# A change to a kernel

A Trainium2 kernel in Tile. Each change is traced through the code before it is run; then its result is given, and at the end why.

## The inputs

From the reference program:

~~~python
D_MODEL = 1024
BATCH = 1
SEQ = 512
DEPTH = 2
EXPAND = 2
D_INNER = EXPAND * D_MODEL
D_POOL = D_INNER // 2
D_SB = D_INNER - D_POOL
POOL_WINDOWS = (2, 4, 8, 16)
N_POOL_GROUPS = len(POOL_WINDOWS)
POOL_GROUP = D_POOL // N_POOL_GROUPS
SB_HEAD_DIM = 64
SB_HEADS = D_SB // SB_HEAD_DIM
SB_BLOCK = 128
CONV_WIDTH = 3
D_CONV = D_INNER
D_IN_EVEN = D_POOL + 3 * D_SB + D_INNER
D_IN_ODD = 3 * D_CONV + D_INNER
N_EVEN = (DEPTH + 1) // 2
N_ODD = DEPTH // 2
EPS = 1e-6
kernel_name = "hybrid_pool_stickbreak_shortconv_adaln"
_drawn_inputs = setup_inputs
def setup_inputs(seed: int = 0) -> dict:
    key = jax.random.key(seed)
    ks = jax.random.split(key, 16)
    f32 = jnp.float32
    D = D_MODEL
    nrm = lambda k, shp, sc: jax.random.normal(k, shp, f32) * sc
    return {
        "x": nrm(ks[0], (BATCH, SEQ, D), 1.0),
        "c": nrm(ks[1], (BATCH, D), 1.0),
        "norm_g": 1.0 + nrm(ks[2], (DEPTH, D), 0.02),
        "ada_w": nrm(ks[3], (DEPTH, D, 3 * D), 0.1 * D ** -0.5),
        "ada_b": nrm(ks[4], (DEPTH, 3 * D), 0.01),
        "even_w_in": nrm(ks[5], (N_EVEN, D, D_IN_EVEN), D ** -0.5),
        "pool_w": nrm(ks[6], (N_EVEN, N_POOL_GROUPS, POOL_GROUP, POOL_GROUP), POOL_GROUP ** -0.5),
        "pool_scale": 1.0 + nrm(ks[7], (N_EVEN, D_POOL), 0.02),
        "even_w_out": nrm(ks[8], (N_EVEN, D_INNER, D), D_INNER ** -0.5),
        "odd_w_in": nrm(ks[9], (N_ODD, D, D_IN_ODD), D ** -0.5),
        "conv_w": nrm(ks[10], (N_ODD, CONV_WIDTH, D_CONV), CONV_WIDTH ** -0.5),
        "conv_b": nrm(ks[11], (N_ODD, D_CONV), 0.01),
        "odd_w_out": nrm(ks[12], (N_ODD, D_INNER, D), D_INNER ** -0.5),
        "final_g": 1.0 + nrm(ks[13], (D,), 0.02),
    }
def setup_inputs(seed=0):
    import zlib
    import numpy as np
    out = dict(_drawn_inputs(seed))
    spreads = {}
    factors = {'ada_b': 2.971, 'pool_scale': 19.607, 'conv_b': 25.831, 'final_g': 7.533}
    for name, (base, spread) in spreads.items():
        noise = np.random.default_rng([zlib.crc32(name.encode()), seed]).standard_normal(out[name].shape)
        drawn = base * np.exp(spread * noise) if base else spread * noise
        out[name] = __import__('jax').numpy.asarray(drawn.astype(out[name].dtype))
    for name, factor in factors.items():
        out[name] = (out[name] * factor).astype(out[name].dtype)
    return out
~~~

## The kernel

This version passes the check below. Lines that stand in the diff are not repeated here, as marked.

~~~python
from contextlib import ExitStack
import concourse.bass as bass
import concourse.tile as tile
from concourse import mybir
from concourse.masks import make_identity
F32 = mybir.dt.float32
F32R = mybir.dt.float32r
AF = mybir.ActivationFunctionType
ALU = mybir.AluOpType
PSUM = bass.MemoryType.PSUM
PE = mybir.EngineType.PE
P = 128
S = 512
D = 1024
KT = D // P
EPS = 1e-6
WINDOWS = (2, 4, 8, 16)
PAD = 16
C_G = 0
C_B = 16
C_PS = 64
C_CW = 72
C_CB = 120
C_FG = 136
C_INV = 144
N_CST = 208
class Trunk:
    def __init__(self, ctx, tc, io):
        self.tc, self.nc, self.io = tc, tc.nc, io
        pool = lambda name, bufs, **kw: ctx.enter_context(tc.tile_pool(name=name, bufs=bufs, **kw))
        self.c1 = pool("c1", 1)
        self.wp = pool("wp", 2)
        self.yp = pool("yp", 9)
        self.ap = pool("ap", 1)
        self.tp = pool("tp", 2)
        self.pm = pool("pm", 3, space=PSUM)
        self.pz = pool("pz", 5, space=PSUM)
        self.units = []
        self.loaded = 0
        self.split_done = 0
# ... lines 41 to 83 stand in the diff
        if part == 1:
            nc.vector.scalar_tensor_tensor(
                col, col, 1.0, self.cst[:, C_G + layer * 8 + kt : C_G + layer * 8 + kt + 1], ALU.add, ALU.mult
# ... lines 87 to 119 stand in the diff
            self.hl[kt][:, sl], t[:, :n], m, self.hh[kt][:, sl].bitcast(F32), ALU.add, ALU.subtract
        )
    def mm3(self, ps, wh, wl, xh, xl, first, last):
        mm = self.nc.tensor.matmul
        mm(ps, wh, xh, start=first, stop=False)
        mm(ps, wh, xl, start=False, stop=False)
        mm(ps, wl, xh, start=False, stop=last)
    def mtile(self):
        wh, wl = self.next_unit()
        ps = self.pm.tile([P, S], F32, tag="m", name="m")
        for k in range(KT):
            c = slice(k * P, (k + 1) * P)
            self.mm3(ps, wh[:, c], wl[:, c], self.hh[k], self.hl[k], k == 0, k == KT - 1)
        return ps
    def ytile(self):
        return (
            self.yp.tile([P, S], F32R, tag="yh", name="yh"),
            self.yp.tile([P, S], F32R, tag="yl", name="yl"),
        )
    def silu_ps(self, ps, tag):
        sg = self.t512(tag)
# ... lines 141 to 157 stand in the diff
        ap = self.ap
        if which == "q":
            qe = ap.tile([P, S], F32R, tag="qe", name="qe")
            qo = ap.tile([P, S], F32R, tag="qo", name="qo")
            nc.scalar.copy(out=qe[lo_half], in_=ps[lo_half])
            nc.scalar.copy(out=qo[hi_half], in_=ps[hi_half])
            nc.vector.tensor_tensor(out=qe[hi_half], in0=ps[lo_half], in1=qe[lo_half].bitcast(F32), op=ALU.subtract)
            nc.vector.tensor_tensor(out=qo[lo_half], in0=ps[hi_half], in1=qo[hi_half].bitcast(F32), op=ALU.subtract)
            self.q = (qe, qo)
        else:
            ks = []
            for own, oth, s in ((lo_half, hi_half, "e"), (hi_half, lo_half, "o")):
                kh = ap.tile([P, S], F32R, tag="kh" + s, name="kh" + s)
                kl = ap.tile([P, S], F32R, tag="kl" + s, name="kl" + s)
                nc.scalar.copy(out=kh[own], in_=ps[own])
                nc.scalar.copy(out=kh[oth], in_=ps[own])
                nc.vector.tensor_tensor(out=kl[own], in0=ps[own], in1=kh[own].bitcast(F32), op=ALU.subtract)
                nc.vector.tensor_tensor(out=kl[oth], in0=ps[own], in1=kh[own].bitcast(F32), op=ALU.subtract)
                ks.append((kh, kl))
            self.k = ks
    ZOFF = {3: 0, 2: 512, 0: 896, 1: 1024}
    TOFF = {0: 0, 1: 512, 3: 896, 2: 1024}
    def attn_z(self, par):
        nc = self.nc
        q = self.q[par]
        kh, kl = self.k[par]
        sw = self.ap.tile([P, 1280], F32, tag="s", name="s", bufs=2)
        fw = self.ap.tile([P, 1281], F32, tag="f", name="f", bufs=2)
        nc.gpsimd.memset(fw[:, 1280:1281], 1.0)
        for blocks in ((3,), (2, 0), (1,)):
            ps = self.pz.tile([P, S], F32, tag="z", name="z")
            o0 = self.ZOFF[blocks[0]]
            for i in blocks:
                n = (i + 1) * P
                o = self.ZOFF[i] - o0
                qs = q[:, i * P : (i + 1) * P]
                nc.tensor.matmul(ps[:, o : o + n], qs, kh[:, :n], start=True, stop=False)
                nc.tensor.matmul(ps[:, o : o + n], qs, kl[:, :n], start=False, stop=True)
            w = sum((i + 1) * P for i in blocks)
            nc.scalar.activation(fw[:, o0 : o0 + w], ps[:, :w], AF.Sigmoid, scale=-0.125)
            nc.scalar.activation(sw[:, o0 : o0 + w], ps[:, :w], AF.Sigmoid, scale=0.125)
            for i in blocks:
                n = (i + 1) * P
                o = self.ZOFF[i]
                d = slice(o + i * P, o + n)
                for t, fill in ((fw, 1.0), (sw, 0.0)):
                    nc.gpsimd.affine_select(
                        out=t[:, d], in_=t[:, d], pattern=[[-1, P]], compare_op=ALU.is_gt,
                        fill=fill, base=0, channel_multiplier=1,
                    )
                r = fw[:, o : o + n][:, ::-1]
                nc.vector.tensor_tensor_scan(r, r, r, 1.0, ALU.mult, ALU.bypass)
        nc.vector.tensor_tensor(out=sw, in0=sw, in1=fw[:, 1:1281], op=ALU.mult)
        return sw
    def attn_t(self, sw):
        nc = self.nc
        ah = self.ap.tile([P, 1280], F32R, tag="ah", name="ah")
        al = self.ap.tile([P, 1280], F32R, tag="al", name="al")
        for cols in ((0,), (1, 3), (2,)):
            ps = self.pz.tile([P, S], F32, tag="z", name="z")
            o0 = self.TOFF[cols[0]]
            for kb in cols:
                for i in range(kb, 4):
                    so = self.ZOFF[i] + kb * P
                    do = self.TOFF[kb] + (i - kb) * P - o0
                    nc.tensor.transpose(ps[:, do : do + P], sw[:, so : so + P], self.ident)
            w = sum((4 - kb) * P for kb in cols)
            self.hilo(ah[:, o0 : o0 + w], al[:, o0 : o0 + w], ps[:, :w])
        return ah, al
    def attn_av(self, head, a):
        vs = self.vs
        ps = self.pm.tile([P, S], F32, tag="m", name="av")
        c = (head % 8) * P
        for n, t in enumerate(a):
            for kb in range(4):
                o = self.TOFF[kb]
                w = (4 - kb) * P
                self.nc.tensor.matmul(
                    ps[:, kb * P :], vs[:, kb, c : c + P], t[:, o : o + w],
                    start=(n == 0 and kb == 0), stop=(n == 1 and kb == 3),
                )
        return ps
    def av_post(self, par, ps, yt):
        nc = self.nc
        own = slice(0, 64) if par == 0 else slice(64, 128)
        oth = slice(64, 128) if par == 0 else slice(0, 64)
        nc.scalar.copy(out=yt[own], in_=ps[oth])
        nc.vector.tensor_tensor(out=yt[own], in0=ps[own], in1=yt[own], op=ALU.add)
    def v_post(self, ps, tb):
        nc = self.nc
        d = self.vs[:, tb].rearrange("p (g c) -> p g c", c=256)
        sp = ps.rearrange("p (g c) -> p g c", c=128)
        nc.scalar.copy(out=d[:, :, 0:64], in_=sp[:, :, 0:64])
        nc.scalar.copy(out=d[:, :, 192:256], in_=sp[:, :, 64:128])
        nc.vector.tensor_tensor(
            out=d[:, :, 64:128], in0=sp[:, :, 0:64], in1=d[:, :, 0:64].bitcast(F32), op=ALU.subtract
        )
        nc.vector.tensor_tensor(
            out=d[:, :, 128:192], in0=sp[:, :, 64:128], in1=d[:, :, 192:256].bitcast(F32), op=ALU.subtract
        )
    def pool_u(self, ps, j):
        nc = self.nc
        w = WINDOWS[j // 2]
        N = S + PAD
        u = self.t512("u", N, 1)
        nc.gpsimd.memset(u[:, :PAD], 0.0)
        nc.scalar.copy(out=u[:, PAD:], in_=ps)
        s, sh, n = u, 1, 0
        while sh < w:
            nx = self.t512("u%d" % (n % 2), N, 1)
            lo = 2 * sh - 1
            nc.gpsimd.tensor_tensor(out=nx[:, lo:], in0=s[:, lo:], in1=s[:, lo - sh : N - sh], op=ALU.add)
            s, sh, n = nx, sh * 2, n + 1
        p = self.t512("t2")
        nc.vector.scalar_tensor_tensor(p, s[:, PAD:], 1.0 / w, u[:, PAD:], ALU.mult, ALU.subtract)
        inv = self.cst[:, C_INV : C_INV + w]
        nc.vector.tensor_tensor(out=s[:, PAD : PAD + w], in0=s[:, PAD : PAD + w], in1=inv, op=ALU.mult)
        nc.vector.tensor_tensor(out=p[:, :w], in0=s[:, PAD : PAD + w], in1=u[:, PAD : PAD + w], op=ALU.subtract)
        h, l = self.ytile()
        self.hilo(h, l, p)
        return h, l
# ... lines 279 to 287 stand in the diff
            t = self.t512("t")
            j = 2 * g + m
            nc.vector.scalar_tensor_tensor(
                t, ps, self.cst[:, C_PS + j : C_PS + j + 1], sgs[m], ALU.mult, ALU.mult
            )
            y = self.ytile()
# ... lines 294 to 373 stand in the diff
                self.mm3v(pv[tb], self.hh[k][:, c], self.hl[k][:, c], wh[:, :512], wl[:, :512], f, l)
            for i in range(3):
                c = slice(512 + i * P, 512 + (i + 1) * P)
                self.mm3(pq[i], wh[:, c], wl[:, c], self.hh[k], self.hl[k], f, l)
        self.qk_post(pq[0], "q")
        self.qk_post(pq[1], "k")
# ... lines 380 to 386 stand in the diff
            st["a"] = self.attn_t(st.pop(("s", p, par)))
        def av(p, par):
            if par == 0:
                st["yt"] = self.t512("yt", bufs=1)
            aps = self.attn_av(2 * p + par, st["a"])
            self.av_post(par, aps, st["yt"])
            if par == 1:
                t = self.t512("t")
                nc.vector.tensor_tensor(out=t, in0=st["yt"], in1=sga.pop(p), op=ALU.mult)
                ya[p] = self.ytile()
# ... lines 397 to 440 stand in the diff
                        wc = slice(kk * 512, (kk + 1) * 512)
                        for tb in range(4):
                            c = slice(tb * P, (tb + 1) * P)
                            self.mm3v(
                                pv[tb], self.hh[k][:, c], self.hl[k][:, c], wh[:, wc], wl[:, wc], k == 0, k == KT - 1
                            )
# ... lines 447 to 481 stand in the diff
            acc = self.t512("t2")
            wc = lambda i: self.cst[:, C_CW + i * 16 + j : C_CW + i * 16 + j + 1]
            nc.vector.tensor_scalar(
                acc, cu[:, PAD:], wc(2), self.cst[:, C_CB + j : C_CB + j + 1], ALU.mult, ALU.add
            )
# ... lines 487 to 515 stand in the diff
    col = lambda a, n: a.reshape(n, P).T
    mt = lambda w, n: w.reshape(KT, P, n, P).transpose(2, 1, 0, 3).reshape(n, P, KT * P)
    a = {}
    a["x"] = f("x")[0].T.reshape(KT, P, S)
    a["c"] = f("c")
    a["ada"] = f("ada_w").transpose(0, 2, 1).reshape(2, 24, P, D)
    w0 = f("even_w_in")[0]
    v = w0[:, 3072:4096]
    sel = np.concatenate([w0[:, :3072], w0[:, 4096:]], axis=1)
    a["w0m"] = mt(sel, 40)
    a["w0s"] = np.concatenate(
        [v[:, :512], w0[:, 1024:1152], w0[:, 2048:2176], w0[:, 5120:5248]], axis=1
    ).reshape(KT, P, 896)
# ... lines 529 to 535 stand in the diff
    a["w1o"] = wo(f("odd_w_out")[0]).reshape(8, P, 2, 1024).transpose(0, 2, 1, 3)
    inv = np.broadcast_to((1.0 / np.arange(1, 17)).astype(np.float32), (P, 16))
    pad = np.zeros((P, N_CST - C_INV - 16), np.float32)
    a["cst"] = np.concatenate(
        [
            col(f("norm_g"), 16), col(f("ada_b"), 48), col(f("pool_scale"), 8), col(f("conv_w"), 48),
            col(f("conv_b"), 16), col(f("final_g"), 8), inv, pad,
        ],
        axis=1,
    )
    return {k: np.ascontiguousarray(t) for k, t in a.items()}
def kernel(**inputs):
# ... lines 548 to 564 stand in the diff
~~~

## The check

Each version is built for the chip and then run in the instruction-level simulator with its race detector on. The run must end, and the outputs must be finite and agree with the reference within bounds. A version can fail by a data race, a semaphore race, a deadlock, NaN or inf, wrong values, a read of memory that it has not written, or a refusal by the build. The simulator fills memory that was never written with NaN and refuses most reads of bytes that still belong to an earlier tile. Tile gives a tile its slot at its first write; tiles of one tag take their slots in the order in which the code first writes them, while other ready work may be reordered; a deadlock over slots is found when the kernel is built. The race detector takes semaphore waits and drains, with what follows from them, as order. Queue order serves between TensorE's matmuls and transposes, except in the row-tile case below; on another engine it does not order a compute instruction's write after an earlier compute instruction's read, whatever the distance. It also counts as data races, when nothing orders them, two engines on one PSUM bank and 32-partition quadrant, reads included; two matmuls from different row tiles of one tiling mode into one bank and quadrant; and two Pool instructions in which different Q7 cores both read or both write the same 16 partitions, the cores being counted from each operand's start partition. A wait on an engine's compute instruction covers its earlier compute instructions. Most reads of SBUF or PSUM bytes last written under another tensor's name are refused, padding included.

## Change 1, to the kernel above

~~~diff
--- before.py
+++ after.py
@@ -41,43 +41,48 @@
         self.used = 0
     def t512(self, tag, n=S, bufs=2):
         return self.tp.tile([P, n], F32, tag=tag, name=tag, bufs=bufs)
-    def hilo(self, hi, lo, src, bias=None):
+    def hilo(self, hi, lo, src, eng=None):
         self.nc.scalar.copy(out=hi, in_=src)
-        self.nc.vector.tensor_tensor(out=lo, in0=src, in1=hi.bitcast(F32), op=ALU.subtract)
-    def add_unit(self, src, cols):
-        self.units.append([src, cols, None, None, None])
+        (eng or self.nc.vector).tensor_tensor(out=lo, in0=src, in1=hi.bitcast(F32), op=ALU.subtract)
+    def add_unit(self, src, cols=1024, lo_eng=None):
+        self.units.append(dict(src=src, cols=cols, lo_eng=lo_eng, dst=None))
         return len(self.units) - 1
     def load_upto(self, n):
         while self.loaded < min(n, len(self.units)):
             u = self.units[self.loaded]
-            raw = self.wp.tile([P, 1024], F32, tag="raw", name="raw", bufs=3)
-            self.nc.sync.dma_start(raw[:, : u[1]], u[0])
-            u[2] = raw
+            u["raw"] = self.wp.tile([P, 1024], F32, tag="raw", name="raw", bufs=3)
+            self.nc.sync.dma_start(u["raw"][:, : u["cols"]], u["src"])
             self.loaded += 1
     def split_upto(self, n):
         while self.split_done < min(n, len(self.units)):
             self.load_upto(self.split_done + 1)
             u = self.units[self.split_done]
-            hi = self.wp.tile([P, 1024], F32R, tag="whi", name="whi")
-            lo = self.wp.tile([P, 1024], F32R, tag="wlo", name="wlo")
-            c = u[1]
-            self.hilo(hi[:, :c], lo[:, :c], u[2][:, :c])
-            u[3], u[4] = hi, lo
+            c = u["cols"]
+            if u["dst"] is None:
+                hi = self.wp.tile([P, 1024], F32R, tag="whi", name="whi", bufs=3)
+                lo = self.wp.tile([P, 1024], F32R, tag="wlo", name="wlo", bufs=3)
+            else:
+                hi, lo = u["dst"]
+            with self.tc.high_priority(offset=200):
+                self.hilo(hi[:, :c], lo[:, :c], u["raw"][:, :c], u["lo_eng"])
+            u["w"] = (hi, lo)
             self.split_done += 1
-    def next_unit(self):
+    def next_unit(self, ahead=2):
         i = self.used
         self.split_upto(i + 1)
         self.load_upto(i + 3)
-        self.split_upto(i + 2)
+        self.split_upto(i + 1 + ahead)
+        self.load_upto(i + 4)
         self.used += 1
-        return self.units[i][3], self.units[i][4]
-    def ada_tile(self, layer, part, kt):
-        nc = self.nc
-        j = part * KT + kt
-        raw = self.wp.tile([P, 1024], F32, tag="raw", name="araw", bufs=3)
-        nc.sync.dma_start(raw, self.io["ada"][layer, j])
-        col = self.ada[:, layer * 24 + j : layer * 24 + j + 1]
-        b = C_B + layer * 24 + j
+        return self.units[i]["w"]
+    def ada_load(self, layer, part, kt):
+        raw = self.wp.tile([P, 1024], F32, tag="araw", name="araw", bufs=3)
+        self.nc.sync.dma_start(raw, self.io["ada"][layer, part * KT + kt])
+        return raw
+    def ada_dot(self, layer, part, kt, raw):
+        nc = self.nc
+        col = self.adacol(layer, part, kt)
+        b = C_B + layer * 24 + part * KT + kt
         nc.vector.tensor_tensor_reduce(
             raw, raw, self.cbc, 1.0, self.cst[:, b : b + 1], ALU.mult, ALU.add, col
         )
@@ -87,33 +92,41 @@
             )
         elif part == 2:
             nc.vector.tensor_scalar_add(col, col, 1.0)
+    def ada_next(self, n):
+        for _ in range(min(n, len(self.ada_rest))):
+            a = self.ada_rest.pop(0)
+            self.ada_dot(*a, self.ada_load(*a))
     def adacol(self, layer, part, kt):
         i = layer * 24 + part * KT + kt
         return self.ada[:, i : i + 1]
-    def sumsq(self, ps, kt, sl, first, last):
+    def square(self, kt, sl, out=None):
+        sq = self.t512("t") if out is None else out
         n = sl.stop - sl.start
-        sq = self.t512("t")
         self.nc.scalar.activation(sq[:, :n], self.x[kt][:, sl], AF.Square)
-        self.nc.tensor.matmul(ps[:, :n], self.ones, sq[:, :n], start=first, stop=last)
-    def rstd(self, ps, n):
-        nc = self.nc
-        v = self.t512("t")
-        nc.vector.tensor_scalar(v[:, :n], ps[:, :n], 1.0 / D, EPS, ALU.mult, ALU.add)
-        r = self.t512("t2")
-        nc.vector.reciprocal(r[:, :n], v[:, :n])
-        s = self.t512("rstd", bufs=1)
-        nc.scalar.activation(s[:, :n], r[:, :n], AF.Sqrt)
-        nc.vector.scalar_tensor_tensor(r[:, :n], s[:, :n], -0.5, s[:, :n], ALU.mult, ALU.mult)
-        nc.vector.tensor_tensor(out=r[:, :n], in0=r[:, :n], in1=v[:, :n], op=ALU.mult)
-        nc.vector.scalar_tensor_tensor(s[:, :n], r[:, :n], 1.5, s[:, :n], ALU.add, ALU.mult)
-        return s
+        return sq
+    def colsum(self, ps, t, first, last):
+        self.nc.tensor.matmul(ps, self.ones, t, start=first, stop=last)
+    def rstd(self, ps, sl):
+        nc = self.nc
+        n = sl.stop - sl.start
+        y = self.rs[:, sl]
+        nc.scalar.activation(y, ps, AF.Abs_reciprocal_sqrt, bias=self.eps, scale=1.0 / D)
+        v = self.t512("t")[:, :n]
+        nc.vector.tensor_scalar(v, ps, 1.0 / D, EPS, ALU.mult, ALU.add)
+        r = self.t512("t2")[:, :n]
+        nc.vector.scalar_tensor_tensor(r, y, -0.5, y, ALU.mult, ALU.mult)
+        nc.vector.tensor_tensor(out=r, in0=r, in1=v, op=ALU.mult)
+        nc.vector.scalar_tensor_tensor(y, r, 1.5, y, ALU.add, ALU.mult)
+        return y
+    def preload_rsqrt(self, after):
+        self.nc.scalar.activation(self.junk, after, AF.Abs_reciprocal_sqrt, bias=self.eps, scale=0.0)
     def make_h(self, layer, kt, rstd, sl):
         nc = self.nc
         n = sl.stop - sl.start
         t = self.t512("t")
         m = self.adacol(layer, 0, kt)
         nc.vector.scalar_tensor_tensor(
-            t[:, :n], self.x[kt][:, sl], self.adacol(layer, 1, kt), rstd[:, :n], ALU.mult, ALU.mult
+            t[:, :n], self.x[kt][:, sl], self.adacol(layer, 1, kt), rstd, ALU.mult, ALU.mult
         )
         nc.scalar.activation(self.hh[kt][:, sl], t[:, :n], AF.Identity, bias=m)
         nc.vector.scalar_tensor_tensor(
@@ -141,17 +154,82 @@
         self.nc.scalar.activation(sg, ps, AF.Sigmoid)
         self.nc.vector.tensor_tensor(out=sg, in0=sg, in1=ps, op=ALU.mult)
         return sg
-    def outproj(self, layer, ys, mts):
-        for mt in mts:
-            wh, wl = self.next_unit()
-            ps = self.pm.tile([P, S], F32, tag="m", name="m")
-            n = len(ys)
-            for k, (yh, yl) in enumerate(ys):
-                c = slice(k * P, (k + 1) * P)
-                self.mm3(ps, wh[:, c], wl[:, c], yh, yl, k == 0, k == n - 1)
-            self.nc.vector.scalar_tensor_tensor(
-                self.x[mt], ps, self.adacol(layer, 2, mt), self.x[mt], ALU.mult, ALU.add
-            )
+    def out_mm(self, ps, w, ys, ks, sl=slice(0, S), n=8):
+        wh, wl = w
+        for k in ks:
+            c = slice(k * P, (k + 1) * P)
+            yh, yl = ys[k]
+            self.mm3(ps[:, sl], wh[:, c], wl[:, c], yh[:, sl], yl[:, sl], k == 0, k == n - 1)
+    def x_add(self, layer, mt, ps, sl=slice(0, S)):
+        x = self.x[mt][:, sl]
+        self.nc.vector.scalar_tensor_tensor(x, ps[:, sl], self.adacol(layer, 2, mt), x, ALU.mult, ALU.add)
+    def mbank(self):
+        return self.pm.tile([P, S], F32, tag="m", name="m")
+    def zbank(self):
+        return self.pz.tile([P, S], F32, tag="z", name="zb")
+    def outproj(self, layer, ys, hook=None):
+        for mt in range(8):
+            w = self.next_unit()
+            ps = self.mbank()
+            self.out_mm(ps, w, ys, range(8))
+            self.x_add(layer, mt, ps)
+            if hook:
+                hook(mt)
+    def outproj_norm(self, layer, ys, late=None):
+        acc = []
+        full, ha, hb = slice(0, S), slice(0, 256), slice(256, S)
+        def post(mt, ps):
+            self.x_add(layer, mt, ps)
+            if mt == 0:
+                acc.append(self.square(mt, full, self.t512("yt", bufs=1)))
+            else:
+                sq = self.square(mt, full)
+                self.nc.vector.tensor_tensor(out=acc[0], in0=acc[0], in1=sq, op=ALU.add)
+        first = 0
+        if late:
+            w0, w1 = self.next_unit(), self.next_unit(1)
+            p0, p1 = self.mbank(), self.mbank()
+            self.out_mm(p0, w0, ys, range(7))
+            late(0)
+            self.out_mm(p1, w1, ys, range(7))
+            late(1)
+            self.out_mm(p0, w0, ys, (7,))
+            post(0, p0)
+            self.out_mm(p1, w1, ys, (7,))
+            post(1, p1)
+            first = 2
+        for mt in range(first, 6):
+            w = self.next_unit()
+            ps = self.mbank()
+            self.out_mm(ps, w, ys, range(8))
+            post(mt, ps)
+        w6, w7 = self.next_unit(), self.next_unit()
+        p6, p7 = self.mbank(), self.mbank()
+        self.out_mm(p6, w6, ys, range(8), ha)
+        self.x_add(layer, 6, p6, ha)
+        s6 = self.square(6, ha)
+        self.out_mm(p7, w7, ys, range(8), ha)
+        self.x_add(layer, 7, p7, ha)
+        s7 = self.square(7, ha)
+        sa = self.zbank()[:, :256]
+        self.out_mm(p6, w6, ys, range(5), hb)
+        self.colsum(sa, acc[0][:, ha], True, False)
+        self.colsum(sa, s6[:, :256], False, False)
+        self.colsum(sa, s7[:, :256], False, True)
+        self.out_mm(p6, w6, ys, range(5, 8), hb)
+        ra = self.rstd(sa, ha)
+        self.x_add(layer, 6, p6, hb)
+        s6b = self.square(6, hb)
+        self.out_mm(p7, w7, ys, range(8), hb)
+        self.x_add(layer, 7, p7, hb)
+        s7b = self.square(7, hb)
+        def second():
+            sb = self.zbank()[:, :256]
+            self.colsum(sb, acc[0][:, hb], True, False)
+            self.colsum(sb, s6b[:, :256], False, False)
+            self.colsum(sb, s7b[:, :256], False, True)
+            return self.rstd(sb, hb)
+        return ra, second
     def qk_post(self, ps, which):
         nc = self.nc
         lo_half, hi_half = slice(0, 64), slice(64, 128)
@@ -279,9 +357,9 @@
     def pool_group(self, g, ps_in, sgs):
         nc = self.nc
         ys = []
-        wh, wl = self.pw
+        wh, wl = self.next_unit()
         for m in range(2):
-            ps = self.pm.tile([P, S], F32, tag="m", name="m")
+            ps = self.mbank()
             for k in range(2):
                 c = slice(k * 256 + m * P, k * 256 + (m + 1) * P)
                 self.mm3(ps, wh[:, c], wl[:, c], ps_in[k][0], ps_in[k][1], k == 0, k == 1)
@@ -294,80 +372,98 @@
             self.hilo(y[0], y[1], t)
             ys.append(y)
         return ys
-    def load_pw(self, g):
-        raw = self.wp.tile([P, 1024], F32, tag="raw", name="praw", bufs=3)
-        self.nc.sync.dma_start(raw[:, :512], self.io["pw"][g])
-        h = self.tp.tile([P, 512], F32R, tag="pwh", name="pwh", bufs=1)
-        l = self.tp.tile([P, 512], F32R, tag="pwl", name="pwl", bufs=1)
-        self.hilo(h, l, raw[:, :512])
-        self.pw = (h, l)
     def run(self):
         nc, io, tc = self.nc, self.io, self.tc
         c1 = self.c1
-        self.cbc = c1.tile([P, D], F32, name="cbc")
-        nc.sync.dma_start(self.cbc, io["c"].broadcast_to([P, D]))
+        crow = self.wp.tile([P, 1024], F32, tag="araw", name="crow", bufs=3)[0:1]
+        nc.sync.dma_start(crow, io["c"])
         self.x = [c1.tile([P, S], F32, name="x%d" % k) for k in range(KT)]
         for k in range(KT):
             nc.sync.dma_start(self.x[k], io["x"][k])
-        self.cst = c1.tile([P, N_CST], F32, name="cst")
-        nc.sync.dma_start(self.cst, io["cst"])
         self.ident = c1.tile([P, P], F32, name="ident")
         make_identity(nc, self.ident)
         self.ones = c1.tile([P, P], F32, name="ones")
         nc.vector.memset(self.ones, 1.0)
+        self.eps = c1.tile([P, 1], F32, name="eps")
+        nc.vector.memset(self.eps, EPS)
+        self.rs = c1.tile([P, S], F32, name="rs")
+        self.junk = c1.tile([P, 1], F32, name="junk")
+        self.cst = c1.tile([P, N_CST], F32, name="cst")
+        self.cbc = c1.tile([P, D], F32, name="cbc")
         self.ada = c1.tile([P, 48], F32, name="ada_cols")
         self.hh = [c1.tile([P, S], F32R, name="hh%d" % k) for k in range(KT)]
         self.hl = [c1.tile([P, S], F32R, name="hl%d" % k) for k in range(KT)]
-        sg = self.wp.tile([P, 1024], F32, tag="raw", name="csg", bufs=3)
-        nc.scalar.activation(sg, self.cbc, AF.Sigmoid)
-        nc.vector.tensor_tensor(out=self.cbc, in0=self.cbc, in1=sg, op=ALU.mult)
         with tc.manual_schedule(engines={PE}):
+            for i in range(2):
+                cs = slice(i * 512, (i + 1) * 512)
+                pc = self.zbank()
+                nc.tensor.matmul(pc, self.ones[0:1, :], crow[:, cs], start=True, stop=True)
+                nc.scalar.activation(self.cbc[:, cs], pc, AF.Sigmoid)
+                nc.vector.tensor_tensor(out=self.cbc[:, cs], in0=self.cbc[:, cs], in1=pc, op=ALU.mult)
+            self.preload_rsqrt(self.cbc[:, 1023:1024])
             self.layer0()
             self.layer1()
-            self.final()
+    POOLS = (6, 7, 4, 5, 2, 3, 0, 1)
     def plan_l0(self):
         io = self.io
         for k in range(KT):
-            self.add_unit(io["w0s"][k], 896)
+            self.add_unit(io["w0s"][k], 896, self.nc.gpsimd)
         self.seq = []
-        U, Q, K, GP, GA = 0, 8, 16, 24, 32
+        base = {"u": 0, "q": 8, "k": 16, "gp": 24, "ga": 32}
         def m(kind, j):
             self.seq.append((kind, j))
-            base = {"u": U, "q": Q, "k": K, "gp": GP, "ga": GA}[kind]
-            self.add_unit(io["w0m"][base + j], 1024)
+            self.add_unit(io["w0m"][base[kind] + j])
+        def pg(g):
+            self.seq.append(("pg", g))
+            self.add_unit(io["pw"][g], 512)
         for p in range(8):
             if p:
-                m("q", p), m("k", p), m("ga", p)
-            m("u", p), m("gp", p)
+                m("q", p), m("k", p)
+                if p % 2 == 0:
+                    pg(self.POOLS[p - 1] // 2)
+                m("ga", p)
+            m("u", self.POOLS[p]), m("gp", self.POOLS[p])
             if p == 4:
                 self.seq.append(("v", 1))
                 for i in range(4):
-                    self.add_unit(io["w0v"][i], 1024)
+                    self.add_unit(io["w0v"][i])
                 self.seq.append(("out", 0))
                 for mt in range(8):
-                    self.add_unit(io["w0o"][mt, 0], 1024)
+                    self.add_unit(io["w0o"][mt, 0])
+        pg(0)
         self.seq.append(("out", 1))
         for mt in range(8):
-            self.add_unit(io["w0o"][mt, 1], 1024)
+            self.add_unit(io["w0o"][mt, 1])
     def layer0(self):
         nc, io = self.nc, self.io
         self.plan_l0()
+        self.plan_l1()
         full = slice(0, S)
-        ps = self.pm.tile([P, S], F32, tag="m", name="ss")
+        ps = self.zbank()
         for k in range(KT):
-            self.sumsq(ps, k, full, k == 0, k == KT - 1)
-        self.ada_tile(0, 0, 0)
-        self.ada_tile(0, 1, 0)
-        rstd = self.rstd(ps, S)
+            sq = self.square(k, full)
+            if k in (0, 2, 4):
+                prev = sq
+                continue
+            if k in (1, 3, 5):
+                nc.vector.tensor_tensor(out=sq, in0=sq, in1=prev, op=ALU.add)
+            self.colsum(ps, sq, k == 1, k == KT - 1)
+        todo = [(0, part, k) for k in range(KT) for part in (0, 1)]
+        raws = [self.ada_load(*todo[i]) for i in range(2)]
+        nc.sync.dma_start(self.cst, io["cst"])
+        rstd = self.rstd(ps, full)
         self.vs = self.ap.tile([P, 4, 1024], F32R, tag="vs", name="vs")
-        pv = [self.pz.tile([P, S], F32, tag="z", name="pv") for _ in range(4)]
-        pq = [self.pm.tile([P, S], F32, tag="m", name="pq") for _ in range(3)]
+        pv = [self.zbank() for _ in range(4)]
+        pq = [self.mbank() for _ in range(3)]
         for k in range(KT):
-            if k + 1 < KT:
-                self.ada_tile(0, 0, k + 1)
-                self.ada_tile(0, 1, k + 1)
+            self.split_upto(k + 1)
+            for part in (0, 1):
+                i = 2 * k + part
+                self.ada_dot(*todo[i], raws[i])
+                if i + 2 < 2 * KT:
+                    raws.append(self.ada_load(*todo[i + 2]))
             self.make_h(0, k, rstd, full)
-            wh, wl = self.next_unit()
+            wh, wl = self.next_unit(1)
             f, l = k == 0, k == KT - 1
             for tb in range(4):
                 c = slice(tb * P, (tb + 1) * P)
@@ -380,7 +476,7 @@
         sga = {0: self.silu_ps(pq[2], "sga")}
         for tb in range(4):
             self.v_post(pv[tb], tb)
-        ada_rest = [(0, 2, k) for k in range(KT)] + [(1, pt, k) for pt in range(3) for k in range(KT)]
+        self.ada_rest = [(0, 2, k) for k in range(KT)] + [(1, pt, k) for pt in range(3) for k in range(KT)]
         ya, yp, pin, sgp = {}, {}, {}, {}
         st = {}
         def tr(p, par):
@@ -397,44 +493,41 @@
                 self.hilo(ya[p][0], ya[p][1], t)
         def z(p, par):
             st[("s", p, par)] = self.attn_z(par)
-        def poolg(g):
-            self.load_pw(g)
-            yp[2 * g], yp[2 * g + 1] = self.pool_group(g, (pin[2 * g], pin[2 * g + 1]), (sgp[2 * g], sgp[2 * g + 1]))
+        p = 0
         for kind, j in self.seq:
             if kind == "q":
+                p = j
                 self.qk_post(self.mtile(), "q")
                 tr(j - 1, 0)
             elif kind == "k":
                 self.qk_post(self.mtile(), "k")
                 av(j - 1, 0)
-                if j % 2 == 0:
-                    poolg(j // 2 - 1)
+            elif kind == "pg":
+                if j == 0:
+                    tr(7, 0)
+                yp[2 * j], yp[2 * j + 1] = self.pool_group(
+                    j, (pin[2 * j], pin[2 * j + 1]), (sgp[2 * j], sgp[2 * j + 1])
+                )
             elif kind == "ga":
                 sga[j] = self.silu_ps(self.mtile(), "sga")
                 tr(j - 1, 1)
                 z(j, 0)
             elif kind == "u":
-                if j == 0:
+                if p == 0:
                     z(0, 0)
                 pin[j] = self.pool_u(self.mtile(), j)
-                z(j, 1)
-                if j:
-                    av(j - 1, 1)
-                for a in ada_rest[:4]:
-                    self.ada_tile(*a)
-                ada_rest = ada_rest[4:]
+                z(p, 1)
+                if p:
+                    av(p - 1, 1)
+                if p < 5:
+                    self.ada_next(2)
             elif kind == "gp":
                 sgp[j] = self.silu_ps(self.mtile(), "sgp")
-                if j == 7:
-                    tr(7, 0)
-                    av(7, 0)
-                    tr(7, 1)
-                    poolg(3)
-                    av(7, 1)
             elif kind == "v":
                 self.vs = self.ap.tile([P, 4, 1024], F32R, tag="vs", name="vs")
-                pv = [self.pz.tile([P, S], F32, tag="z", name="pv") for _ in range(4)]
+                pv = [self.zbank() for _ in range(4)]
                 for i in range(4):
+                    self.ada_next(2)
                     wh, wl = self.next_unit()
                     for kk in range(2):
                         k = 2 * i + kk
@@ -447,35 +540,55 @@
                 for tb in range(4):
                     self.v_post(pv[tb], tb)
             else:
-                g = j
-                ys = [yp[4 * g + i] for i in range(4)] + [ya[4 * g + i] for i in range(4)]
-                self.outproj(0, ys, range(8))
+                if j == 0:
+                    ys = [yp[i] for i in self.POOLS[:4]] + [ya[i] for i in range(4)]
+                    self.outproj(0, ys, lambda mt: self.ada_next(1))
+                else:
+                    def late(i):
+                        if i == 0:
+                            av(7, 0)
+                            tr(7, 1)
+                        else:
+                            av(7, 1)
+                            ys[7] = ya[7]
+                            self.preload_rsqrt(st["yt"][:, 0:1])
+                    ys = [yp[i] for i in self.POOLS[4:]] + [ya[4 + i] for i in range(3)] + [None]
+                    self.ra, self.second = self.outproj_norm(0, ys, late)
     def mm3v(self, ps, hh, hl, wh, wl, first, last):
         mm = self.nc.tensor.matmul
         mm(ps, hh, wh, start=first, stop=False)
         mm(ps, hh, wl, start=False, stop=False)
         mm(ps, hl, wh, start=False, stop=last)
-    def layer1(self):
-        nc, io = self.nc, self.io
-        full = slice(0, S)
+    def plan_l1(self):
+        io = self.io
         for g in range(2):
             for j in range(8 * g, 8 * g + 8):
                 for part in (1, 2, 3, 0):
-                    self.add_unit(io["w1m"][part * 16 + j], 1024)
+                    self.add_unit(io["w1m"][part * 16 + j])
             for mt in range(8):
-                self.add_unit(io["w1o"][mt, g], 1024)
-        ps = self.pm.tile([P, S], F32, tag="m", name="ss")
-        for k in range(KT):
-            self.sumsq(ps, k, full, k == 0, k == KT - 1)
-        rstd = self.rstd(ps, S)
-        for k in range(KT):
-            self.make_h(1, k, rstd, full)
+                self.add_unit(io["w1o"][mt, g])
+    def layer1(self):
+        nc = self.nc
+        ha, hb = slice(0, 256), slice(256, S)
+        ra = self.ra
+        ws = [self.next_unit() for _ in range(4)]
+        pj = [self.mbank() for _ in range(2)] + [self.zbank() for _ in range(2)]
+        for half, sl in enumerate((ha, hb)):
+            for k in range(KT):
+                self.make_h(1, k, ra, sl)
+                c = slice(k * P, (k + 1) * P)
+                for (wh, wl), ps in zip(ws, pj):
+                    self.mm3(ps[:, sl], wh[:, c], wl[:, c], self.hh[k][:, sl], self.hl[k][:, sl], k == 0, k == KT - 1)
+                if half == 0 and k == 2:
+                    rb = self.second()
+            ra = rb
         ys = []
         for j in range(16):
-            pc = self.mtile()
+            get = (lambda: pj.pop(0)) if j == 0 else self.mtile
+            pc = get()
             gc = self.t512("t")
             nc.scalar.copy(out=gc, in_=pc)
-            pu = self.mtile()
+            pu = get()
             cu = self.t512("u", S + PAD, 1)
             nc.gpsimd.memset(cu[:, :PAD], 0.0)
             nc.vector.tensor_tensor(out=cu[:, PAD:], in0=pu, in1=gc, op=ALU.mult)
@@ -487,29 +600,32 @@
             for i in (1, 0):
                 o = PAD - 2 + i
                 nc.vector.scalar_tensor_tensor(acc, cu[:, o : o + S], wc(i), acc, ALU.mult, ALU.add)
-            pg = self.mtile()
+            pg = get()
             sg = self.t512("sga")
             nc.scalar.activation(sg, pg, AF.Silu)
-            pb = self.mtile()
+            pb = get()
             nc.vector.tensor_tensor(out=acc, in0=acc, in1=pb, op=ALU.mult)
             nc.vector.tensor_tensor(out=acc, in0=acc, in1=sg, op=ALU.mult)
             y = self.ytile()
             self.hilo(y[0], y[1], acc)
             ys.append(y)
-            if j % 8 == 7:
-                self.outproj(1, ys[j - 7 : j + 1], range(8))
-    def final(self):
-        nc = self.nc
-        ps = self.pm.tile([P, S], F32, tag="m", name="ss")
-        for k in range(KT):
-            self.sumsq(ps, k, slice(0, S), k == 0, k == KT - 1)
-        rstd = self.rstd(ps, S)
-        for k in range(KT):
-            o = self.t512("t")
-            nc.vector.scalar_tensor_tensor(
-                o, self.x[k], self.cst[:, C_FG + k : C_FG + k + 1], rstd, ALU.mult, ALU.mult
-            )
-            nc.sync.dma_start(self.io["out"][k], o)
+            self.ada_next(1)
+            if j == 7:
+                self.outproj(1, ys)
+                ys = []
+        self.preload_rsqrt(sg[:, 0:1])
+        ra, second = self.outproj_norm(1, ys)
+        for half, sl in enumerate((ha, hb)):
+            if half:
+                ra = second()
+            for q in range(2):
+                o = self.ap.tile([P, 4, 256], F32, tag=("s", "f")[q], name="o", bufs=2)
+                for i in range(4):
+                    k = 4 * q + i
+                    nc.vector.scalar_tensor_tensor(
+                        o[:, i], self.x[k][:, sl], self.cst[:, C_FG + k : C_FG + k + 1], ra, ALU.mult, ALU.mult
+                    )
+                nc.sync.dma_start(self.io["out"][half, q], o)
 def _layout(inp):
     import numpy as np
     f = lambda n: np.asarray(inp[n])
@@ -529,7 +645,8 @@
     a["w0v"] = v[:, 512:].reshape(4, 2, P, 512).transpose(0, 2, 1, 3).reshape(4, P, 1024)
     wo = lambda w: w.reshape(16, P, 8, P).transpose(2, 1, 0, 3)
     w0o = wo(f("even_w_out")[0])
-    order = [0, 1, 2, 3, 8, 9, 10, 11, 4, 5, 6, 7, 12, 13, 14, 15]
+    pools = list(Trunk.POOLS)
+    order = pools[:4] + [8, 9, 10, 11] + pools[4:] + [12, 13, 14, 15]
     a["w0o"] = w0o[:, :, order].reshape(8, P, 2, 1024).transpose(0, 2, 1, 3)
     a["pw"] = f("pool_w")[0].reshape(4, 2, P, 256).transpose(0, 2, 1, 3).reshape(4, P, 512)
     a["w1m"] = mt(f("odd_w_in")[0], 64)
@@ -548,17 +665,17 @@
     import numpy as np
     import concourse.bacc as bacc
     from concourse.bass_utils import run_bass_kernel_spmd
-    nc = bacc.Bacc("TRN2", target_bir_lowering=False, num_devices=1)
+    nc = bacc.Bacc("TRN2", target_bir_lowering=False, num_devices=1, dynamic_dma_scratch_size=1024)
     a = _layout(inputs)
     arrays = {"in_" + k: v for k, v in a.items()}
     io = {
         k: nc.dram_tensor("in_" + k, v.shape, mybir.dt.from_np(v.dtype), kind="ExternalInput").ap()
         for k, v in a.items()
     }
-    io["out"] = nc.dram_tensor("out", (KT, P, S), F32, kind="ExternalOutput").ap()
+    io["out"] = nc.dram_tensor("out", (2, 2, P, 4, 256), F32, kind="ExternalOutput").ap()
     with tile.TileContext(nc) as tc:
         with ExitStack() as ctx:
             Trunk(ctx, tc, io).run()
     r = run_bass_kernel_spmd(nc, [arrays], core_ids=[0])
-    o = np.asarray(r.results[0]["out"]).reshape(D, S)
-    return np.ascontiguousarray(o.T).reshape(1, S, D)
+    o = np.asarray(r.results[0]["out"]).transpose(0, 4, 1, 3, 2)
+    return np.ascontiguousarray(o).reshape(1, S, D)
~~~

### Trace

1. Hunks in order.
 - `hilo` takes an engine; `add_unit` builds a dict with `dst=None`; the tags `whi`/`wlo` go from 2 to 3 slots, `next_unit` gets `ahead=2`, and adaLN loads move to their own tag `araw` (3 slots).
 - `sumsq` becomes `square` plus `colsum`; `rstd` writes into `self.rs` through `Abs_reciprocal_sqrt`; `preload_rsqrt` is added.
 - `outproj` is split up; `outproj_norm` is new (banks `m` and `z`, halves of 256 columns).
 - Pool weights become units (`pg`) instead of `load_pw`.
 - Setup: `crow`, and `cbc` through a matmul with K=1; new tiles `eps`, `rs`, `junk`.
 - `plan_l0`, `layer0`: `POOLS` order, split of units on GpSimd, deferred attention in `late`.
 - `layer1`: four units and four banks opened together, two halves.
 - Final norm in halves into tags `s`/`f`; `_layout` order, DMA scratch 1024, output shape (2,2,128,4,256).

2. `hilo` on GpSimd: is every operand in SBUF? `lo_eng` is given only to the `w0s` units, whose `raw`, `hi` and `lo` are all `wp` tiles. No PSUM operand reaches GpSimd. Closed by `self.add_unit(io["w0s"][k], 896, self.nc.gpsimd)`.

3. Space grows, so the bytes per partition are added up.
 - `c1`: `x`, `hh`, `hl` 3·16384 = 49152; `cbc` 4096, `rs` 2048, `cst` 832, `ident` and `ones` 1024, `ada` 192, `eps` and `junk` padded 64. Total 57408.
 - `wp`: four tags of 3·4096 = 49152.
 - `yp`: 2·9·2048 = 36864.
 - `ap`: q 4096, k 8192, `s` 10240, `f` 2·5152 = 10304, `ah`/`al` 10240, `vs` 16384. Total 59456.
 - `tp`: `t`, `t2`, `sga`, `sgp` 16384; `yt` 2048; `u`, `u0`, `u1` 6336. Total 24768.
 The sum is 227648. The Trainium skill's SBUF page gives 224 KiB active, 229376, less the scratch. If 1024 is the scratch per partition, about 228,200 remain and the sum fits by about 550 bytes. The former version sums to 211200 against about 212,800 with 16 KiB of scratch, which agrees with this way of counting.

4. Setup: `crow` is `[0:1]` of an `araw` tile, written by `nc.sync.dma_start(crow, io["c"])` and read by the matmul with `self.ones[0:1, :]`. K=1, M=128, N=512: one bank and legal operands. `cbc` is then written by the Sigmoid before the multiply reads it. `eps` is memset before any activation reads it. `cst` is loaded before the first `ada_dot` in code order. These close.

5. First statistic: squares 0 and 1, 2 and 3, 4 and 5 are summed in pairs, while 6 and 7 go alone. `colsum` runs at k = 1, 3, 5, 6, 7 with start at k == 1 and stop at k == 7. All eight squares are counted. Tag `t` has two slots, and `prev` and `sq` fill exactly two. Closed.

6. Refined root: v = ss/D + EPS and y0 ≈ v^-1/2; `r = -0.5*y*y`, times v, then `(r + 1.5)*y`. This is one Newton step, and `y` is the slice of `self.rs`. `ha` and `hb` use disjoint columns. Values close.

7. Tag `yh` has 9 slots. At `pg(2)` in trip p=4 the live ones are yp6, yp7, ya0, ya1, ya2, pin4, pin5, then yp4 and yp5: 9. pin4 and pin5 are then free, and pin2 and ya3 take their places. At `pg(0)`: yp2, yp3, ya4, ya5, ya6, pin0, pin1, yp0, yp1 make 9; ya7 follows once pin0 is free. It fits. `_layout` orders w0o by `pools[:4] + [8..11] + pools[4:] + [12..15]`, which matches both `ys` lists.

8. Weight slots in layer 0. In `late`, `next_unit()` splits w0, w1, w2 (three slots), and `next_unit(1)` asks up to w2 only. No fourth is needed before w0's last matmul. At w6, w7: `next_unit()` for w6 splits up to layer 1's unit 0, and for w7 up to unit 1. Unit 1 needs w6's slot, and w6's matmuls do not depend on unit 1. Closed.

9. Weight slots in layer 1: `ws = [self.next_unit() for _ in range(4)]`. Call the units L0..L3. The slots come from
 `hi = self.wp.tile([P, 1024], F32R, tag="whi", name="whi", bufs=3)`
 unless `u["dst"]` is set. Who sets it? `add_unit` puts `dst=None`; `plan_l1` calls `self.add_unit(io["w1m"][part * 16 + j])`, with no such argument; `split_upto` only reads it. No line assigns it, so all four units use the three-slot tag.

10. Run the loop by hand. Half 0, k=0: `for (wh, wl), ps in zip(ws, pj)` issues three matmuls each with L0, L1, L2, then three with L3. Half 0, k=1 again uses L0 to L3, and so on until half 1, k=7. L0's last read is therefore the first trio at half 1, k=7.
 L3's first write needs a slot. Tag order gives L0, L1, L2 the three slots, once w6 and w7 are released, and L3 must take the one that L0 holds. L0 is released only after all its accessors, so after half 1, k=7.
 TensorE stands under `tc.manual_schedule(engines={PE})`, so its instructions keep the code's order: L3's trio at half 0, k=0 comes before L0's trio at half 1, k=7.
 Cycle: L3 split waits for L0's release; that waits for matmuls at k=7; those stand behind the k=0 matmul of L3; that waits for the L3 split.

11. Could the cycle break? Could the scheduler move L0's later matmuls ahead? Even without manual order, `hh[k][:, ha]` would let half 0 of L0 run early. With the manual PE order it may not. `high_priority(offset=200)` changes when the split is preferred, not whether a slot exists. The prefetches of L4 and L5 ask for still more slots behind L3 and cannot relieve it. The cycle stands on every schedule.

12. Banks in the same place: `pj` takes two `m` and two `z`; `m` has 3 and `z` has 5, and `second()` takes a further `z`. Banks suffice, so the weight tag alone is short. Final outputs: `o` is 4096 bytes in the `s`/`f` slots of 5120 and more, and transpose (0,4,1,3,2) restores sequence by half and column, features by q, i, partition. Closed.

13. Weighing: values, banks and y slots close, and space fits narrowly. The certain fault is four simultaneously needed `whi`/`wlo` tiles on three slots, with `dst` never set. A deadlock over slots is found at the build, before anything runs. The forecast is a deadlock in layer 1's interleaved projection.

Verdict before the run: it deadlocks (chance of passing: 4 in 100).

### Result

The version deadlocked.

~~~text
DeadlockException: Deadlock detected!
Tile u_4545 (needed by I-4546, InstMemset from kernel.py::593) is waiting for a slot of tag 'u' (without tag= or offset=, a tile's tag is its name) of pool 'tp' (bufs=1); all of that tag's slots are held by u_4462.
Tile whi_4171 (needed by I-4173, InstTensorCopy from kernel.py::45) is waiting for a slot of tag 'whi' (without tag= or offset=, a tile's tag is its name) of pool 'wp' (bufs=3); all of that tag's slots are held by whi_4032, whi_4038, whi_4165.
Tile t_4193 (needed by I-4194, InstTensorScalarPtr from kernel.py::128) is waiting for a slot of tag 't' (without tag= or offset=, a tile's tag is its name) of pool 'tp' (bufs=2); all of that tag's slots are held by t_4136, t_4163.
Tile raw_4187 (needed by I-4188, InstDMACopy from kernel.py::54) is waiting for a slot of tag 'raw' (without tag= or offset=, a tile's tag is its name) of pool 'wp' (bufs=3); all of that tag's slots are held by raw_4169, raw_4175, raw_4181.
If the tiles on a line above must be live at the same time, raise bufs= for their tag or give some of them another tag.
  line 676, in kernel: with tile.TileContext(nc) as tc:
~~~

## Trying a fix

Steps 9 and 10 found the `whi` half: `whi_4171` is L3, behind L0, L1 and L2. The `t` line shows a second cycle. Both slots are held by `t_4136` and `t_4163`, the squares `s6b` and `s7b` that change 1 leaves for `second()`. `layer1` calls `second()` only at `k == 2`, but `make_h` at k=0 first needs `t_4193`. The k=0 matmuls need that result, and they precede the `colsum` reads in the manual PE order. The `raw` and `u` lines only follow. A repair has to supply two more weight pairs and two square buffers without new space: `vs` is dead after `av(7, 1)` and holds exactly two pairs through `dst`; `u0` and `u1` are idle after `pool_u`.

~~~diff
--- before.py
+++ after.py
@@ -220,8 +220,8 @@
         ra = self.rstd(sa, ha)
         self.x_add(layer, 6, p6, hb)
-        s6b = self.square(6, hb)
+        s6b = self.square(6, hb, self.t512("u0", bufs=1))
         self.out_mm(p7, w7, ys, range(8), hb)
         self.x_add(layer, 7, p7, hb)
-        s7b = self.square(7, hb)
+        s7b = self.square(7, hb, self.t512("u1", bufs=1))
         def second():
             sb = self.zbank()[:, :256]
@@ -572,4 +572,7 @@
         ha, hb = slice(0, 256), slice(256, S)
         ra = self.ra
+        wx = self.ap.tile([P, 4, 1024], F32R, tag="vs", name="wx")
+        for i in range(2):
+            self.units[self.used + 2 + i]["dst"] = (wx[:, 2 * i], wx[:, 2 * i + 1])
         ws = [self.next_unit() for _ in range(4)]
         pj = [self.mbank() for _ in range(2)] + [self.zbank() for _ in range(2)]
~~~

At the patched line `self.used` is L0's index, and L0 and L1 are already split, so L2 and L3 go to `wx`. L4 takes the third slot, and L5 may wait for L0 because no opened matmul needs it. Both `t` slots are free for `make_h`. All tags keep their size, so the total stays at 227648. The risk left is what the build never reached: the new root activation and races in the halves. Chance of passing: 82 in 100.

The patched version passed the check.

The run confirms that the build now finds slots for every tile, and that values, space and the race detector hold in the simulator; the patched version was not run on a chip. The patch cures both cycles and gives up no part of the change. Calling `second()` before the first `make_h` would also free `t`, at the cost of that overlap. No run tested either half alone. The try is wrong that a repair has to supply two weight pairs and two square buffers. By the code, one of each would do: with only L3 outside the tag, L4 and L5 may both wait, and with only one square moved, `make_h` has the other `t` slot. No run tested that smaller form.

## Why change 1 failed

Two rules decide: a slot is freed only after all of its tile's readers, and `manual_schedule(engines={PE})` keeps TensorE in code order. A tile whose last reader stands late in that order must therefore leave enough slots for whatever the earlier matmuls need.

For the weights, the interleaved loop sets the number: every unit in `ws` stays live until half 1, k=7. For the squares, the closure sets it: writing them in `outproj_norm` but reading them in `second()` stretches their lives across the first trips of `layer1`. Either shortage alone closes a cycle, so more room for weights alone would still have left the build deadlocked.

Before the change, `mtile` used one unit at a time. `sumsq` gave each square its matmul at once, and all of them were emitted before the first `make_h`.

On a chip. The build stops while the instructions are being ordered, so no program exists and nothing reaches a chip.

The trace in hindsight. Steps 9 to 11 decided the weight half, and they hold.

Step 12 is false: "the weight tag alone is short". Tag `t` is short too, and this blocks even the first matmul of `layer1`. The trace counted tag `t` only in the first statistic, never across `outproj_norm` and `layer1`.

The sums of step 3 recount to 227648 and 211200; the scratch per partition was an assumption there. The patched version keeps those tags and slot counts, so its pass settles that they fit. It also bears out step 7 on the `yh` slots and the reordered `w0o`.

To carry over. When a change interleaves work across units or defers a read into a closure, count for each tag the tiles still awaiting a later reader in the fixed TensorE order, small scratch tags such as `t` as well as weights. Add the tiles of that tag that must be live at once for the work ahead of that reader, and compare the sum with `bufs`. Here two squares wait on the two slots of `t`, and `make_h` needs one more.
